# A change to a kernel

A Trainium2 kernel in raw Bass. Each change is traced through the code before it is run; then its result is given, and at the end why.

## The inputs

From the reference program:

~~~python
D_MODEL = 1024
BATCH = 1
SEQ = 256
DEPTH = 2
DEC_BATCH = 8
DEC_SEQ = 8
PAST_LEN = 2048
PAGE_SIZE = 128
HEAD_DIM = 64
N_HEADS = 8
N_KV_HEADS = 2
GROUP = N_HEADS // N_KV_HEADS
ATTN_DIM = N_HEADS * HEAD_DIM
KV_DIM = N_KV_HEADS * HEAD_DIM
WINDOW = 128
ATTN_SCALE = HEAD_DIM ** -0.5
CONV_DIM = 256
CONV_WIDTH = 3
N_MEM = 256
MEM_HEADS = 4
MEM_DIM = MEM_HEADS * HEAD_DIM
N_BRANCH = 3
IN_DIM = ATTN_DIM + 2 * KV_DIM + 3 * CONV_DIM + MEM_DIM + N_BRANCH * D_MODEL
D_FF = 2816
N_EXPERTS = 8
TOP_K = 2
N_DENSE = (DEPTH + 1) // 2
N_MOE = DEPTH // 2
ALPHA = (2 * DEPTH) ** 0.25
BETA = (8 * DEPTH) ** -0.25
LN_EPS = 1e-5
kernel_name = "hybrid_swa_sink_shortconv_memxattn_moe_deepnorm_step"
~~~

The reference program's inputs, by name, type and shape:

~~~text
x_prompt: float32 [1, 256, 1024]
x_sample: float32 [8, 8, 1024]
mem_prompt: float32 [1, 256, 1024]
cache_win_k: float32 [2, 8, 128, 2, 64]
cache_win_v: float32 [2, 8, 128, 2, 64]
cache_conv: float32 [2, 8, 2, 256]
cache_mem_k: float32 [2, 8, 256, 4, 64]
cache_mem_v: float32 [2, 8, 256, 4, 64]
w_in: float32 [2, 1024, 4864]
conv_w: float32 [2, 3, 256]
sink: float32 [2, 8]
p_attn: float32 [2, 512, 1024]
p_conv: float32 [2, 256, 1024]
p_mem: float32 [2, 256, 1024]
w_o: float32 [2, 1024, 1024]
w_mem_k: float32 [2, 1024, 256]
w_mem_v: float32 [2, 1024, 256]
ln1_g: float32 [2, 1024]
ln1_b: float32 [2, 1024]
ln2_g: float32 [2, 1024]
ln2_b: float32 [2, 1024]
ffn_w_gate: float32 [1, 1024, 2816]
ffn_w_up: float32 [1, 1024, 2816]
ffn_w_down: float32 [1, 2816, 1024]
router_w: float32 [1, 1024, 8]
router_b: float32 [1, 8]
exp_w_gate: float32 [1, 8, 1024, 2816]
exp_w_up: float32 [1, 8, 1024, 2816]
exp_w_down: float32 [1, 8, 2816, 1024]
~~~

## The kernel

This version passes the check below. Parts that the changes do not touch are left out, as marked.

~~~python
from contextlib import ExitStack
import concourse.bass as bass
from concourse import mybir
F32 = mybir.dt.float32
F32R = mybir.dt.float32r
BF16 = mybir.dt.bfloat16
I32 = mybir.dt.int32
U32 = mybir.dt.uint32
ALU = mybir.AluOpType
ACT = mybir.ActivationFunctionType
AX = mybir.AxisListType.X
P = 128
D = 1024
KD = D // P
# ... lines 15 to 18 left out
T = NP + NS
HD = 64
NEG = -1.0e30
SCALE = HD ** -0.5
ALPHA = 4 ** 0.25
# ... lines 24 to 29 stand in the diff
UNIT = 2048
RING = 6
HI_RING = 3
HALVES = (slice(0, UNIT // 2), slice(UNIT // 2, UNIT))
RING_MOE = 11
AHEAD = HI_RING - 1
# ... lines 36 to 40 left out
          + [3840 + 256 * i for i in range(4)]
          + [1792 + 256 * i for i in range(4)])
def layer_units(l):
    z = [("z", l, i) for i in range(19)]
# ... lines 45 to 51 stand in the diff
UNIT_OF = {u: n for n, u in enumerate(STREAM)}
HIDDEN = [(512 * h, min(512, FF - 512 * h)) for h in range(6)]
def matrix_units(kind, first, halves):
    units = []
    for h in range(first, first + halves):
        at, width = HIDDEN[h]
        units += [(kind, at, width, k, UNIT // width) for k in range(0, KD, UNIT // width)]
# ... lines 59 to 70 left out
MOE_FIRST = RING_MOE - 3
# ... lines 72 to 108 left out
def beside_units():
    after = {0: [], 1: [("event", "memk", 0, 0)], 3: []}
# ... lines 111 to 118 left out
    order = {"pv": 0, "event": 1, "scores": 2}
    for w in after:
        after[w].sort(key=lambda x: 3 if x[0] == "event" and x[1] != "probs" else order[x[0]])
# ... lines 122 to 127 left out
for _u in layer_units(0):
# ... lines 129 to 134 left out
    else:
        OUTS += [("wo", 2 * _u[2]), ("wo", 2 * _u[2] + 1)]
OUT_NO = {o: n for n, o in enumerate(OUTS)}
OUT_SIGNAL, _mid = {}, 0
for _k, _u in enumerate(layer_units(0)):
    _n = {"z": 2, "wo": 2, "pattn": 4, "pconv": KD, "pmem": KD}[_u[0]]
    for _m in range(_n):
        _mid += _m < _n - 1
        OUT_SIGNAL[OUTS[len(OUT_SIGNAL)]] = (_k, _m == _n - 1, _mid)
# ... lines 144 to 149 stand in the diff
        end = nc.sbuf_usable_end
        place = {"at": base}
        def at(name, shape, dt, offset):
            words = 1
            for s in shape[1:]:
                words *= s
            assert offset + 4 * words <= end, (name, offset + 4 * words - end)
            return nc.alloc_sbuf_tensor_at(name, shape, dt, offset=offset)
        def take(name, shape, dt=F32):
# ... lines 159 to 164 left out
        def sem(name):
            return ctx.enter_context(nc.semaphore(name))
        ring_at = place["at"]
        raw = [at(f"raw{s}", [P, UNIT], F32, ring_at + 4 * UNIT * s) for s in range(RING)]
        low = [at(f"low{s}", [P, UNIT], F32R, ring_at + 4 * UNIT * s) for s in range(RING)]
        place["at"] = ring_at + 4 * UNIT * RING
        high = [take(f"high{s}", [P, UNIT], F32R) for s in range(HI_RING)]
# ... lines 172 to 175 left out
        mean_of = take("mean_of", [P, P])
# ... lines 177 to 183 left out
        eps = take("eps", [P, 1])
        std_at = place["at"]
        std = take("std", [P, T])
# ... lines 187 to 198 left out
        mix_at = place["at"]
        gate = take("gate", [P, KD, T])
        sq_dense = at("sq_dense", [P, KD, T], F32, mix_at)
# ... lines 202 to 227 left out
        xstage = at("xstage", [P, 3, D], F32, mix_at)
        mstage = at("mstage", [P, 2, D], F32, mix_at + 12288)
        mTh = at("mTh", [P, KD, NP], F32R, oah_at)
        mTl = at("mTl", [P, KD, NP], F32R, oah_at + 8192)
        mtok = at("mtok", [P, 2, 2, 256], F32, mix_at + 36864)
        vstage = at("vstage", [76, P], F32, mix_at + 40960)
        hTh = at("hTh", [P, 22, T], F32R, mix_at)
# ... lines 235 to 240 stand in the diff
        xsam = take("xsam", [P, D], F32R)
        xel = take("xel", [P, KD, 2 * P], F32R)
        acc = take("acc", [P, 3, D])
# ... lines 244 to 246 left out
        ygh = take("ygh", [P, 2, D], F32R)
# ... lines 248 to 285 left out
        raw_moe = raw + [at(f"raw{s}", [P, UNIT], F32, ext_at + 4 * UNIT * (s - RING))
                         for s in range(RING, RING_MOE)]
        gain = at("gain", [P, D], F32, ring_at + 4 * UNIT)
        shift = at("shift", [P, D], F32, ring_at + 4 * UNIT + 4 * D)
        low_moe = low + [at(f"low{s}", [P, UNIT], F32R, ext_at + 4 * UNIT * (s - RING))
                         for s in range(RING, RING_MOE)]
        ps = ctx.enter_context(nc.psum_tensor("ps", [P, 8, 512], F32))
# ... lines 293 to 298 stand in the diff
        unit_done = sem("unit_done")
        zeroed = sem("zeroed")
        ld_x = [sem(f"ld_x{t}") for t in range(3)]
# ... lines 302 to 333 left out
        ld_memk = sem("ld_memk")
        ld_memv = sem("ld_memv")
        ld_wink = sem("ld_wink")
# ... lines 337 to 343 stand in the diff
        std_done = sem("std_done")
        rstd_done = sem("rstd_done")
        normed = sem("normed")
# ... lines 347 to 351 left out
        ff_h = sem("ff_h")
        ff_hi = sem("ff_hi")
        ff_lo = sem("ff_lo")
        down_mm = sem("down_mm")
# ... lines 356 to 400 left out
        START = [(bank, k % 3, 4 * (k // 3)) for k, bank in enumerate((2, 3, 4, 5, 6, 7))]
# ... lines 402 to 411 left out
        def attention_out(j):
# ... lines 413 to 422 left out
            if kind == "smem":
                for a in range(2):
                    for p in range(2):
                        h = slice(64 * a, 64 * a + 64)
                        src = ps[h, 3, 128 * p:128 * p + 128].rearrange("p (b c) -> p b c", c=32)[
# ... lines 428 to 436 left out
        def unit_source(u):
# ... lines 438 to 444 left out
            if kind == "pconv":
                return A["p_conv"][l].rearrange("(k p) n -> p k n", p=P)
            if kind == "pmem":
                return A["p_mem"][l].rearrange("(k p) n -> p k n", p=P)
            if kind == "wo":
                return A["w_o"][l].rearrange("(k p) n -> p k n", p=P)[:, :, 256 * i:256 * i + 256]
            if kind == "fg":
                return A["ffn_w_gate"][0].rearrange("(k p) n -> p k n", p=P)[:, :, 256 * i:256 * i + 256]
# ... lines 453 to 459 stand in the diff
        def _(sp):
            for t in range(2):
                sp.dma_start(xstage[:, t, :], A["x_prompt"][0, 128 * t:128 * t + 128, :]).then_inc(ld_x[t], 16)
            sp.dma_start(xstage[0:64, 2, :], A["x_sample"].rearrange("b t d -> (b t) d")).then_inc(ld_x[2], 16)
            for h in range(2):
                ks = slice(4 * h, 4 * h + 4)
                sp.dma_start(tiled(raw[0], 256)[:, ks], unit_source(STREAM[0])[:, ks]).then_inc(ld_first[h], 16)
            for n, u in enumerate(STREAM):
                if n == 0:
                    continue
                if n == 1:
                    for t in range(2):
                        sp.dma_start(mstage[:, t, :], A["mem_prompt"][0, 128 * t:128 * t + 128, :]).then_inc(ld_mem, 16)
                s = n % RING
                if n >= RING:
                    sp.wait_ge(unit_done, n - RING + 1)
                if u[0] == "pattn":
                    rows = A["p_attn"][u[1]].rearrange("(a g d) n -> a d g n", a=2, g=4)
                    for a in range(2):
                        sp.dma_start(tiled(raw[s], 512)[64 * a:64 * a + 64],
# ... lines 480 to 486 stand in the diff
                unit = EXPERT[m % NX]
                s = (m + MOE_FIRST) % RING_MOE
                if unit[0] == "d":
                    i = unit[1]
                    src = A["exp_w_down"][0][expert(e), 256 * i:256 * i + 256, :]
                    sp.dma_start(tiled(raw_moe[s], D), src.rearrange("o (k p) n -> p (o k) n", p=P)).then_inc(ld[s], 16)
                    return
                kind, at, width, k, nk = unit
                src = A["exp_w_gate" if kind == "g" else "exp_w_up"][0][expert(e), P * k:P * (k + nk), at:at + width]
                sp.dma_start(tiled(raw_moe[s], width), src.rearrange("o (k p) n -> p (o k) n", p=P)).then_inc(ld[s], 16)
            def pair_of_experts(step):
                experts = [(step * 2 + i) % NE for i in range(3)]
                for m in range(2, NPAIR + 2):
                    sp.wait_ge(unit_done, step * NPAIR + (N_DENSE - RING_MOE + m + 1))
                    expert_unit(experts[m // NX], m)
            sp.wait_ge(pv_mm, 2 * NJ)
            sp.wait_ge(tr_mm, 2 * N_EVENTS)
            for m in range(2):
                expert_unit(0, m)
            sp.wait_ge(unit_done, N_DENSE)
            sp.wait_ge(dma_mid, 16 * (8 + 20 * 2))
            for step in range(PAIRS - 1):
                pair_of_experts(step)
            sp.wait_ge(rt_total, 1)
# ... lines 511 to 513 left out
            sp.wait_ge(unit_done, total * NPAIR + (N_DENSE - RING_MOE + 5))
            for buf, name in ((gain, "ln2_g"), (shift, "ln2_b")):
                sp.dma_start(buf[:, :], A[name][1:2, :].to_broadcast([P, D])).then_inc(ld_gb, 16)
            for t, (t0, tn) in enumerate(TILES):
                sp.wait_ge(fin_cp, t + 1)
                dst = (O["y_prompt"][0, t0:t0 + tn, :] if t < 2
                       else O["y_sample"].rearrange("b t d -> (b t) d"))
                sp.dma_start(dst, yout[0:tn, t, :]).then_inc(dma_y, 16)
            sp.wait_ge(dma_y, 16 * 3)
        @block.gpsimd
        def _(pool):
            steps = [0]
            def link(ins):
                steps[0] += 1
                ins.then_inc(pchain, 1)
                pool.wait_ge(pchain, steps[0])
# ... lines 530 to 532 left out
            pool.memset(mean_of[:, :], 1.0 / D).then_inc(const, 1)
# ... lines 534 to 538 left out
            pool.memset(eps[:, :], EPS).then_inc(const, 1)
# ... lines 540 to 543 left out
            for i, name in enumerate(("ln1_g", "ln1_b", "ln2_g", "ln2_b")):
                pool.dma_start(vstage[16 * i:16 * i + 16, :],
                               A[name].rearrange("l (k p) -> (l k) p", p=P)).then_inc(ld_vec, 16)
            pool.dma_start(vstage[64:76, :], A["conv_w"].rearrange("l w (k p) -> (l w k) p", p=P)).then_inc(ld_vec, 16)
# ... lines 548 to 555 left out
            pool.wait_ge(ld[UNIT_OF[MEM_UNITS[-1]]], 16)
            load_mem_k(0, 0)
            load_mem_v(0, 0)
            for l in range(2):
                pool.dma_start(sink_p[:, l, :], A["sink"][l:l + 1, :].to_broadcast([P, 8])).then_inc(ld_const, 16)
                for kv in range(2):
                    for b in range(4):
                        pool.dma_start(
                            sink_s[32 * b:32 * b + 32, l, kv:kv + 1],
                            A["sink"][l, 4 * kv:4 * kv + 4].unsqueeze(1).to_broadcast([4, 8]).unsqueeze(2)
                        ).then_inc(ld_const, 16)
            for i, (buf, name) in enumerate(((mtok, "mem_k_prompt"), (mv, "mem_v_prompt"))):
                for l in range(2):
                    pool.wait_ge(mem_cp, 2 * i + l + 1)
# ... lines 570 to 579 stand in the diff
                if l == 0:
                    for c in range(2):
                        for name, out in (("cache_win_k", "win_k_sample"), ("cache_win_v", "win_v_sample")):
                            pool.dma_start(O[out][c, :, 0:P - TS].rearrange("b j h d -> b (j h d)"),
                                           A[name][c, :, TS:P].rearrange("b j h d -> b (j h d)")).then_inc(dma_out, 16)
# ... lines 585 to 587 left out
                pool.dma_start(wstage[:, :, :], A["cache_win_k"][l].rearrange("b j h d -> j b (h d)")).then_inc(ld_wink, 16)
# ... lines 589 to 591 left out
                pool.dma_start(win_v[:, :, :], A["cache_win_v"][l].rearrange("b j h d -> j b (h d)")).then_inc(ld_winv, 16)
# ... lines 593 to 600 left out
                pool.dma_start(O["conv_prompt"][l, 0], uout[0:2, :]).then_inc(dma_mid, 16)
                pool.dma_start(O["conv_sample"][l].rearrange("b r c -> (b r) c"), uout[2:18, :]).then_inc(dma_mid, 16)
                if l == 0:
                    pool.wait_ge(tr_mm, e0 + EVENT_NO[("wink", 0, 0)] + 1)
# ... lines 605 to 610 stand in the diff
            pool.dma_start(rb[:, :], A["router_b"][0:1, :].rearrange("o e -> e o")).then_inc(ld_const, 16)
            link(pool.memset(ones[:, :], 1.0))
            link(pool.memset(slot[:, :, :].bitcast(F32), 0.0))
            link(pool.memset(ygh[:, :, :].bitcast(F32), 0.0))
# ... lines 615 to 624 left out
        def _(act):
            def hi(n):
                if n >= N_DENSE:
                    hi_moe(0, n - N_DENSE)
                    return
# ... lines 630 to 636 stand in the diff
                act.wait_ge(unit_done, step * NPAIR + (N_DENSE + m - HI_RING + 1))
                act.activation(high[(N_DENSE + m) % HI_RING][:, :], raw_moe[s][:, :], ACT.Copy).then_inc(hi_done, 1)
            def start_part(k):
                act.wait_ge(start_tr, k + 1)
                bank, t, f = START[k]
                t0, tn = TILES[t]
                src = ps[:, bank, :].rearrange("p (f t) -> p f t", t=P)[:, :, 0:tn]
                act.activation((xh if k < X_STARTS else mTh)[:, f:f + 4, t0:t0 + tn], src, ACT.Copy).then_inc(start_hi, 1)
            for h, done in ((0, first_hi), (1, hi_done)):
# ... lines 646 to 648 left out
                act.activation(high[0][:, HALVES[h]], raw[0][:, HALVES[h]], ACT.Copy).then_inc(done, 1)
            hi(1)
            act.wait_ge(const, CONSTS)
            def memory():
                for k in range(X_STARTS, len(START)):
                    start_part(k)
                for n, u in enumerate(MEM_UNITS):
                    hi(UNIT_OF[u] + AHEAD)
                    if n in (1, 2):
                        l = n - 1
                        act.wait_ge(mkT_tr, l + 1)
                        act.activation(mkT[:, l, :, :], ps[:, 4 + l, :].rearrange("p (a m) -> p a m", m=256),
                                       ACT.Copy).then_inc(mkT_cp, 1)
            def event_copy(l, e):
                kind, g, r = e
                act.wait_ge(tr_mm, l * N_EVENTS + EVENT_NO[e] + 1)
                if kind == "memk":
                    act.activation(mem_kT[:, 2 * r:2 * r + 2, :, :],
                                   ps_tr[:, :, :].rearrange("p b (a m) -> p b a m", m=256), ACT.Copy).then_inc(tr_cp, 1)
                elif kind == "kvtok":
# ... lines 669 to 672 left out
                    act.activation(uext[:, :, NP + 2:].rearrange("p f (b t) -> p f b t", t=TS + 2)[:, :, :, 0:2],
                                   ps_tr[:, 0, 384:416].rearrange("p (f b r) -> p f b r", f=2, r=2),
                                   ACT.Copy).then_inc(tr_cp, 1)
# ... lines 676 to 693 left out
            def exps(l, j):
# ... lines 695 to 703 left out
                for g in range(n):
                    src, scale = (sc, 1.0) if win else (ps_sc, SCALE)
                    last = act.activation(sc[:, g, 0:w], src[:, g, 0:w], ACT.Exp, bias=small[:, 8 + g:9 + g],
                                          scale=scale, accum_out=small[:, 16 + g:17 + g])
# ... lines 708 to 715 left out
            def z_copy(l, f):
                n = l * len(OUTS) + OUT_NO[("z", f)]
                wait_out(act, l, ("z", f))
                src = ps[:, n % 3, 0:T]
# ... lines 720 to 730 left out
                elif f < 2:
# ... lines 732 to 734 left out
                    for a in range(2):
                        h = slice(64 * a, 64 * a + 64)
                        last = act.activation(qm_diag[h, p, :, (2 * p + a) * 8:(2 * p + a) * 8 + 8],
                                              src[h, NP:T].rearrange("p (b t) -> p b t", t=8), ACT.Copy)
                else:
                    g = (f - 14) % 8
                    if f >= 22:
                        act.wait_ge(merge_done, l * len(MERGES)
# ... lines 743 to 758 stand in the diff
                    out, done = (xh, xh_done) if split else (x, x_done)
                    act.activation(out[:, f, :], sq[:, f, :], ACT.Identity, scale=g, bias=b).then_inc(done, 1)
            def mixer(l):
                units = layer_units(l)
                for i, u in enumerate(units):
                    n = UNIT_OF[u]
                    hi(n + AHEAD)
                    if u[0] == "z":
                        z_copy(l, 2 * u[2])
                        z_copy(l, 2 * u[2] + 1)
                        if u[2] == 7:
                            act.wait_ge(conv_done, l + 1)
                            act.activation(och[:, :, :], hbc[:, 4:6, :], ACT.Copy).then_inc(och_done, 1)
# ... lines 772 to 778 left out
                        else:
                            exps(l, work[1])
                    if u[0] == "pattn":
# ... lines 782 to 787 stand in the diff
                for half in range(2):
                    hi(UNIT_OF[("fg" if half == 0 else "fu", 0, i)] + AHEAD)
                    if half == 0 and i >= 1:
                        act.wait_ge(ff_h, i)
                        act.activation(hTh[:, 2 * i - 2:2 * i, :], hfull[:, (i - 1) % 2, :, :], ACT.Copy).then_inc(ff_hi, 1)
                    if half == 1:
                        act.wait_ge(unit_done, UNIT_OF[("fg", 0, i)] + 1)
                        if i >= 2:
                            act.wait_ge(ff_h, i - 1)
# ... lines 797 to 804 stand in the diff
            def xtok_hi(k):
                t, half = k % 3, slice(512 * (k // 3), 512 * (k // 3) + 512)
                act.wait_ge(xt_mm, k + 1)
                if t < 2:
                    act.activation(xtokh[:, t, half], ps[:, XT_BANK[k], :], ACT.Copy).then_inc(xt_hi, 1)
                else:
                    act.activation(xsam[:, half], ps[:, XT_BANK[k], :], ACT.Copy).then_inc(xt_hi, 1)
            def gathered(first, c, bank=7):
                act.wait_ge(gath_mm, first + (c + 1))
                act.activation(xeh[:, 2 * c:2 * c + 2, :], ps[:, bank, :].rearrange("p (f s) -> p f s", s=2 * P),
                               ACT.Copy).then_inc(xe_hi, 1)
            def hidden_hi(at, h):
                tiles = HIDDEN[h][1] // P
                act.wait_ge(e_tr, at + (h + 1))
                act.activation(heh[:, HID_TILE[h]:HID_TILE[h] + tiles, :],
                               ps[:, 6, 0:P * tiles].rearrange("p (f s) -> p f s", s=P), ACT.Copy).then_inc(e_hi, 1)
            act.wait_ge(rt_mm, 1)
            act.wait_ge(ld_const, CONST_LOADS + 32)
            act.activation(logitT[:, :], ps[0:NE, 0, 0:T], ACT.Identity, bias=rb[:, 0:1]).then_inc(rt_bias, 1)
# ... lines 824 to 827 left out
            def residual(k):
                half = slice(512 * (k // 3), 512 * (k // 3) + 512)
                act.wait_ge(xt_lo, k + 1)
                act.activation(acc[:, k % 3, half], ps[:, XT_BANK[k], :], ACT.Copy, scale=ALPHA).then_inc(acc_cp, 1)
# ... lines 832 to 838 left out
            act.activation(row_f[:, 2:3], eps[:, 0:1], ACT.Copy).then_inc(e_silu, 1)
            def pair_of_experts(step):
                act.activation(row_f[:, 3:4], eps[:, 0:1], ACT.Silu)
                for m in range(NPAIR):
# ... lines 843 to 852 left out
                    if n == NX - 1:
                        act.wait_ge(unit_done, step * NPAIR + (N_DENSE + m + 1))
                        act.wait_ge(slot_cp, step * 3 + 3)
                        act.activation(ygh[:, j, :], ps[:, 0:2, :].rearrange("p b n -> p (b n)"), ACT.Copy,
                                       scale=gs[:, j:j + 1]).then_inc(y_hi, 1)
# ... lines 858 to 864 left out
            def total_of(t):
                act.wait_ge(acc_done, 2 * t + 2)
                act.activation(yout[:, t, :], acc[:, t, :], ACT.Copy, accum_out=stat[:, t, 0:1]).then_inc(sum_done, 1)
            def deviation(t):
# ... lines 869 to 872 left out
                act.activation(stat[:, t, 3:4], stat[:, t, 2:3], ACT.Sqrt, scale=1.0 / D, bias=eps[:, 0:1]).then_inc(sdev_done, 1)
# ... lines 874 to 880 left out
        def _(dve):
            links = [0]
            def link(ins):
                links[0] += 1
                ins.then_inc(chain, 1)
                dve.wait_ge(chain, links[0])
            def lo_moe(step, m):
                s = (m + MOE_FIRST) % RING_MOE
                dve.wait_ge(hi_done, step * NPAIR + (N_DENSE + m + 1))
                dve.tensor_tensor(low_moe[s][:, :], raw_moe[s][:, :],
                                  high[(N_DENSE + m) % HI_RING][:, :].bitcast(F32), ALU.subtract).then_inc(lo_done, 1)
            def lo(n):
                if n >= N_DENSE:
# ... lines 894 to 901 stand in the diff
                src = ps[:, bank, :].rearrange("p (f t) -> p f t", t=P)[:, :, 0:tn]
                high_part, low_part = (xh, xl) if k < X_STARTS else (mTh, mTl)
                dve.wait_ge(start_hi, k + 1)
                dve.tensor_tensor(low_part[:, f:f + 4, t0:t0 + tn], src,
                                  high_part[:, f:f + 4, t0:t0 + tn].bitcast(F32), ALU.subtract).then_inc(start_lo, 1)
            for h, (before_it, done) in enumerate(((first_hi, first_lo), (hi_done, lo_done))):
# ... lines 908 to 910 left out
                dve.tensor_tensor(low[0][:, HALVES[h]], raw[0][:, HALVES[h]],
                                  high[0][:, HALVES[h]].bitcast(F32), ALU.subtract).then_inc(done, 1)
            lo(1)
            def memory():
                for k in range(X_STARTS, len(START)):
                    start_part(k)
                for n, u in enumerate(MEM_UNITS):
                    lo(UNIT_OF[u] + AHEAD)
                    dve.wait_ge(unit_done, UNIT_OF[u] + 1)
# ... lines 920 to 930 left out
            for bg in range(2):
                first, last_key = row_f[:, 2:3], row_f[:, 3:4]
# ... lines 933 to 989 left out
            def conv(l):
# ... lines 991 to 1006 left out
                dve.tensor_tensor(c_gate[:, :, :], c_gate[:, :, :], b_gate, ALU.mult).then_inc(conv_done, 1)
# ... lines 1008 to 1012 left out
            def merge(l, kind, f):
                n = l * len(OUTS) + OUT_NO[(kind, f)]
                wait_out(dve, l, (kind, f))
                if kind == "pconv":
                    dve.scalar_tensor_tensor(merged[:, f, :], gate[:, f, :], 1.0, ps[:, n % 3, 0:T],
                                             ALU.add, ALU.mult).then_inc(merge_done, 1)
                else:
                    link(dve.scalar_tensor_tensor(gate[:, f, :], gate[:, f, :], 1.0, ps[:, n % 3, 0:T], ALU.add, ALU.mult))
                    dve.tensor_tensor(merged[:, f, :], merged[:, f, :], gate[:, f, :], ALU.add).then_inc(merge_done, 1)
            def merged_lo(l, f):
# ... lines 1023 to 1043 stand in the diff
                        dve.wait_ge(xh_done, KD * L + f)
                        dve.tensor_tensor(xl[:, f - 1, :], x[:, f - 1, :], xh[:, f - 1, :].bitcast(F32),
                                          ALU.subtract).then_inc(xl_done, 1)
                    if vec is not None and f < KD:
                        dve.wait_ge(normed, KD * L + f + 1)
                        dve.tensor_scalar(x[:, f, :], sq[:, f, :], vecs[:, vec + f:vec + f + 1],
                                          vecs[:, vec + 16 + f:vec + 17 + f], ALU.mult, ALU.add).then_inc(x_new, 1)
            def mixer(l):
                pending = None
                for i, u in enumerate(layer_units(l)):
# ... lines 1054 to 1072 left out
                    if u == ("z", l, 8):
                        dve.wait_ge(och_done, l + 1)
                        dve.tensor_tensor(ocl[:, :, :], hbc[:, 4:6, :], och[:, :, :].bitcast(F32), ALU.subtract).then_inc(ocl_done, 1)
# ... lines 1076 to 1081 left out
                    for work in SLOTS.get(i, ()):
                        if work[0] == "pv":
                            o_low(l, work[1])
                        elif work[0] == "scores":
# ... lines 1086 to 1091 stand in the diff
            layer_norm(0, 0)
            def ffn_low(i):
                dve.wait_ge(ff_hi, i + 1)
                dve.tensor_tensor(hTl[:, 2 * i:2 * i + 2, :], hfull[:, i % 2, :, :],
                                  hTh[:, 2 * i:2 * i + 2, :].bitcast(F32), ALU.subtract).then_inc(ff_lo, 1)
            for i in range(NBLK):
                lo(UNIT_OF[("fg", 0, i)] + AHEAD)
                if i >= 1:
                    ffn_low(i - 1)
                lo(UNIT_OF[("fu", 0, i)] + AHEAD)
                dve.wait_ge(ff_silu, i + 1)
                dve.wait_ge(unit_done, UNIT_OF[("fu", 0, i)] + 1)
                if i >= 2:
                    dve.wait_ge(ff_lo, i - 1)
# ... lines 1106 to 1119 stand in the diff
            dve.wait_ge(x_done, KD)
            dve.memset(pos[:, :, :], 1.0e6)
            dve.memset(gates[:, :, :], 0.0)
            def xtok_lo(k):
                t, half = k % 3, slice(512 * (k // 3), 512 * (k // 3) + 512)
                dve.wait_ge(xt_hi, k + 1)
                if t < 2:
                    dve.tensor_tensor(xtokl[:, t, half], ps[:, XT_BANK[k], :], xtokh[:, t, half].bitcast(F32),
                                      ALU.subtract).then_inc(xt_lo, 1)
                else:
                    dve.tensor_tensor(xsam[64:128, half], ps[64:128, XT_BANK[k], :], xsam[64:128, half].bitcast(F32),
                                      ALU.subtract).then_inc(xt_lo, 1)
# ... lines 1132 to 1136 left out
            dve.tensor_tensor(pair[:, :, 0:1], top[:, :, 1:2], top[:, :, 0:1], ALU.subtract).then_inc(rt_diff, 1)
# ... lines 1138 to 1251 left out
            def centre(t):
                dve.wait_ge(mean_done, t + 1)
                dve.scalar_tensor_tensor(yout[:, t, :], acc[:, t, :], stat[:, t, 1:2], gain[:, :], ALU.add, ALU.mult
                                         ).then_inc(fin_g, 1)
# ... lines 1256 to 1276 left out
        def _(pe):
            def product(out, wh, wl, ah, al, first, last):
                pe.matmul(out, wh, ah, start=first, stop=False)
                pe.matmul(out, wl, ah, start=False, stop=False)
                return pe.matmul(out, wh, al, start=False, stop=last)
# ... lines 1282 to 1284 left out
            def start_part(k):
                bank, t, f0 = START[k]
# ... lines 1287 to 1296 left out
            def memory():
# ... lines 1298 to 1301 left out
                for n, u in enumerate(MEM_UNITS):
                    wh, wl = weights(UNIT_OF[u])
# ... lines 1304 to 1441 left out
            def free_bank(l, q):
# ... lines 1443 to 1445 left out
                if kind == "z":
                    pe.wait_ge(z_cp, l * 38 + f + 1)
                elif kind == "wo":
# ... lines 1449 to 1454 stand in the diff
                    if n == 0:
                        pe.wait_ge(first_lo, 1)
                        wh, wl = high[0], low[0]
                    else:
                        wh, wl = weights(n)
                    if u[0] in ("z", "wo"):
# ... lines 1461 to 1474 left out
                    if side_by_side:
                        qs = [OUT_NO[tile] for tile in tiles]
                        for k in range(KD):
                            if n == 0 and k % 4 == 0:
                                pe.wait_ge(start_lo, 3 * (k // 4) + 3)
                            if n == 0 and k == KD // 2:
                                pe.wait_ge(lo_done, 1)
# ... lines 1482 to 1493 left out
                    for m, tile in enumerate(() if side_by_side else tiles):
                        q = OUT_NO[tile]
                        free_bank(l, q)
                        for k in range(kn):
                            c = slice(width * k + 128 * m, width * k + 128 * m + 128)
                            last = product(ps[:, (l * len(OUTS) + q) % 3, 0:T], wh[:, c], wl[:, c],
# ... lines 1500 to 1505 stand in the diff
                    for work in SLOTS.get(i, ()):
                        if work[0] == "pv":
                            values(l, work[1])
                        elif work[0] == "event":
# ... lines 1510 to 1533 stand in the diff
                    wh, wl = weights(n)
                    if i >= 2 and half == 0:
                        pe.wait_ge(ff_h, i - 1)
                    order = [(m, k) for m in range(2) for k in range(KD)]
                    if i == 0 and half == 0:
                        order.sort(key=lambda mk: mk[1])
                    for m, k in order:
                        if i == 0 and half == 0 and m == 0:
                            pe.wait_ge(xl_done, k + 1)
                        c = slice(256 * k + 128 * m, 256 * k + 128 * m + 128)
# ... lines 1544 to 1566 stand in the diff
                last = pe.matmul(ps[0:NE, 0, 0:T], rw[:, k, :], x[:, k, :], start=k == 0, stop=k == KD - 1)
            last.then_inc(rt_mm, 1)
            def turn(bank, cols, columns, tn, eye):
                last = pe.transpose(ps[0:tn, bank, cols], columns, eye)
                if tn < P:
                    last = pe.matmul(ps[tn:P, bank, cols], columns, eye, start=True, stop=True)
# ... lines 1573 to 1596 left out
            def gather(c, bank=7):
                for f in range(2):
                    cols = slice(P * (2 * c + f), P * (2 * c + f) + P)
# ... lines 1600 to 1628 left out
            def pair_of_experts(step):
                for m in range(NPAIR):
# ... lines 1631 to 1634 left out
                    wh, wl = high[(N_DENSE + m) % HI_RING], low_moe[(m + MOE_FIRST) % RING_MOE]
# ... lines 1636 to 1649 left out
                    else:
                        kind, col, width, k0, nk = unit
# ... lines 1652 to 1731 left out
def kernel(**inputs):
# ... lines 1733 to 1737 left out
    arrays, A, O = {}, {}, {}
    for name in _INS:
        a = _np.ascontiguousarray(inputs[name])
        arrays[f"in_{name}_dram"] = a
        A[name] = nc.dram_tensor(f"in_{name}_dram", a.shape, _mybir.dt.from_np(a.dtype), kind="ExternalInput").ap()
    for name, shape in _OUTS:
        O[name] = nc.dram_tensor(f"out_{name}_dram", shape, _mybir.dt.float32, kind="ExternalOutput").ap()
# ... lines 1745 to 1747 left out
~~~

## The check

Each version is built for the chip and then run in the instruction-level simulator with its race detector on. The run must end, and the outputs must be finite and agree with the reference within bounds. A version can fail by a data race, a semaphore race, a deadlock, NaN or inf, wrong values, a read of memory that it has not written, or a refusal by the build. The simulator fills memory that was never written with NaN and refuses most reads of bytes that still belong to an earlier tile.

## Change 1, to the kernel above

~~~diff
--- before.py
+++ after.py
@@ -24,6 +24,9 @@
 EPS = 1e-5
 FF = 2816
 NBLK = FF // 256
+KF = FF // P
+DOWN_K = ((0, 8), (8, 16), (16, KF))
+NDOWN = 4 * len(DOWN_K)
 NE = 8
 ROUNDS = 3
 PAIRS = NE // 2
@@ -45,7 +48,7 @@
     return (z[0:11] + [("pconv", l, 0)] + z[11:15] + [("pmem", l, 0)] + z[15:19]
             + [("pattn", l, i) for i in range(2)] + [("wo", l, i) for i in range(4)])
 def ffn_units():
-    return [(k, 0, i) for i in range(NBLK) for k in ("fg", "fu")] + [("fd", 0, i) for i in range(NBLK)]
+    return [(k, 0, i) for i in range(NBLK) for k in ("fg", "fu")] + [("fd", 0, i) for i in range(NDOWN)]
 MEM_UNITS = [(k, l, 0) for k in ("mk", "mv") for l in range(2)]
 STREAM = layer_units(0)[:1] + MEM_UNITS + layer_units(0)[1:] + ffn_units() + layer_units(1)
 N_DENSE = len(STREAM)
@@ -144,6 +147,9 @@
 OUT_MIDS = _mid
 MERGES = [o for o in OUTS if o[0] in ("pconv", "pmem", "pattn")]
 MERGE_NO = {o: n for n, o in enumerate(MERGES)}
+def columns(n):
+    kind, _, i = STREAM[n]
+    return slice(0, 256 * (DOWN_K[i % 3][1] - DOWN_K[i % 3][0]) if kind == "fd" else UNIT)
 def build_trunk(nc, A, O):
     with ExitStack() as ctx:
         base = (nc.sbuf_base + 63) // 64 * 64
@@ -235,6 +241,10 @@
         hTl = at("hTl", [P, 22, T], F32R, mix_at + 4 * 22 * T)
         silu = at("silu", [P, 2, 2, T], F32, mix_at + 8 * 22 * T)
         hfull = at("hfull", [P, 2, 2, T], F32, mix_at + 8 * 22 * T + 16 * T)
+        stats_at = (mix_at + 4 * KD * T, mix_at + 8 * 22 * T)
+        stats = [at(f"stats{i}", [P, 7, T], F32, stats_at[i]) for i in range(2)]
+        S1, S2, SQ, SHIFT, MU = 0, 1, 2, 4, 5
+        MUSQ = 6
         place["at"] = scratch_at
         xtokh = take("xtokh", [P, 2, D], F32R)
         xtokl = take("xtokl", [P, 2, D], F32R)
@@ -293,6 +303,7 @@
         ps_sc = ps[:, 4:6, :].rearrange("p b (s w) -> p (b s) w", w=256)
         ps_tr = ps[:, 6:8, :]
         MEAN, VAR = 4, 5
+        DOWN_BANK = (4, 5, 6, 7, 0, 1, 2, 3)
         ld = [sem(f"loaded{s}") for s in range(RING_MOE)]
         hi_done = sem("hi_done")
         lo_done = sem("lo_done")
@@ -337,7 +348,15 @@
         ld_winv = sem("ld_winv")
         ld_conv = sem("ld_conv")
         resid = sem("resid")
+        first_mm = sem("first_mm")
+        first_cp = sem("first_cp")
+        shifted = sem("shifted")
+        ahead = sem("ahead")
+        summed = sem("summed")
+        sq_summed = sem("sq_summed")
         mean_mm = sem("mean_mm")
+        mean_cp = sem("mean_cp")
+        var_done = sem("var_done")
         centered = sem("centered")
         squared = sem("squared")
         var_mm = sem("var_mm")
@@ -453,7 +472,8 @@
             if kind == "fu":
                 return A["ffn_w_up"][0].rearrange("(k p) n -> p k n", p=P)[:, :, 256 * i:256 * i + 256]
             assert kind == "fd"
-            return A["ffn_w_down"][0][256 * i:256 * i + 256, :].rearrange("(k p) n -> p k n", p=P)
+            k0, k1 = DOWN_K[i % 3]
+            return A["ffn_w_down"][0][P * k0:P * k1, 256 * (i // 3):256 * (i // 3) + 256].rearrange("(k p) n -> p k n", p=P)
         def tiled(buf, width):
             return buf[:, :].rearrange("p (k n) -> p k n", n=width)
         @block.sync
@@ -480,7 +500,7 @@
                                      rows[a, :, :, 512 * u[2]:512 * u[2] + 512]).then_inc(ld[s], 16)
                 else:
                     src = unit_source(u)
-                    sp.dma_start(tiled(raw[s], src.shape[2]), src).then_inc(ld[s], 16)
+                    sp.dma_start(tiled(raw[s], src.shape[2])[:, 0:src.shape[1]], src).then_inc(ld[s], 16)
             def expert(e):
                 return slice(e, e + 1) if isinstance(e, int) else bass.ds(e, 1)
             def expert_unit(e, m):
@@ -570,10 +590,32 @@
                     for t in range(2):
                         pool.dma_start(O[name][l, 0, 128 * t:128 * t + 128].rearrange("m h d -> m (h d)"),
                                        buf[:, l, t, :]).then_inc(dma_mid, 16)
+            def sums(L):
+                st = stats[L % 2]
+                for f in range(1, KD - 1):
+                    if f == 1:
+                        pool.wait_ge(shifted, 2 * L + 2)
+                    else:
+                        pool.wait_ge(resid, KD * L + f + 1)
+                        pool.wait_ge(summed, 6 * L + f - 1)
+                        pool.wait_ge(sq_summed, 6 * L + f - 1)
+                    pool.tensor_tensor(st[:, S1, :], x[:, 0, :] if f == 1 else st[:, S1, :], x[:, f, :], ALU.add
+                                       ).then_inc(summed, 1)
+                    pool.wait_ge(squared, KD * L + f + 1)
+                    pool.tensor_tensor(st[:, S2, :], st[:, SQ if f == 1 else S2, :], st[:, SQ + f % 2, :], ALU.add
+                                       ).then_inc(sq_summed, 1)
+            def centre(L):
+                pool.wait_ge(mean_cp, L + 1)
+                for f in range(KD):
+                    if f == KD - 1:
+                        pool.wait_ge(squared, KD * L + KD)
+                    pool.tensor_tensor(x[:, f, :], x[:, f, :], stats[L % 2][:, MU, :], ALU.subtract).then_inc(centered, 1)
             for l in range(2):
                 e0, j0 = l * N_EVENTS, l * NJ
                 if l == 1:
-                    pool.wait_ge(unit_done, UNIT_OF[("fd", 0, NBLK - 1)] + 1)
+                    sums(1)
+                    centre(1)
+                    pool.wait_ge(unit_done, UNIT_OF[("fd", 0, NDOWN - 1)] + 1)
                     pool.memset(qm_diag[:, :, :, :], 0.0).then_inc(zeroed, 1)
                     pool.memset(uext[:, :, :], 0.0).then_inc(zeroed, 1)
                 pool.dma_start(ustage[:, :], A["cache_conv"][l].rearrange("b r c -> (b r) c")).then_inc(ld_conv, 16)
@@ -605,6 +647,8 @@
                     load_mem_k(1, 0)
                     pool.wait_ge(pv_mm, j0 + 4)
                     load_mem_v(1, 0)
+                sums(2 * l)
+                centre(2 * l)
                 pool.wait_ge(dma_mid, 16 * (8 + 20 * (l + 1)))
             pool.wait_ge(unit_done, N_DENSE)
             pool.dma_start(rw[:, :, :], A["router_w"][0].rearrange("(k p) e -> p k e", p=P)).then_inc(ld_const, 16)
@@ -630,7 +674,7 @@
                 act.wait_ge(ld[n % RING], LD_VALUE[n])
                 if n >= HI_RING:
                     act.wait_ge(unit_done, n - HI_RING + 1)
-                act.activation(high[n % HI_RING][:, :], raw[n % RING][:, :], ACT.Copy).then_inc(hi_done, 1)
+                act.activation(high[n % HI_RING][:, columns(n)], raw[n % RING][:, columns(n)], ACT.Copy).then_inc(hi_done, 1)
             def hi_moe(step, m):
                 s = (m + MOE_FIRST) % RING_MOE
                 act.wait_ge(ld[s], step * LDX_STEP + (LD_BASE[s] + 16 * (m // RING_MOE + 1)))
@@ -743,16 +787,25 @@
                                     + MERGE_NO[("pconv" if f < 30 else "pmem", g)] + 1)
                     last = act.activation(gate[:, g, :], src, ACT.Tanh, scale=0.5)
                 last.then_inc(z_cp, 1)
+            def first_mean(L):
+                act.wait_ge(first_mm, L + 1)
+                act.activation(stats[L % 2][:, SHIFT, :], ps[:, MEAN, 0:T], ACT.Copy, scale=4.0).then_inc(first_cp, 1)
+            def square(L, f):
+                if f < 2:
+                    act.wait_ge(shifted, 2 * L + f + 1)
+                else:
+                    act.wait_ge(resid, KD * L + f + 1)
+                    act.wait_ge(sq_summed, 6 * L + max(f - 2, 1))
+                act.activation(stats[L % 2][:, SQ + f % 2, :], x[:, f, :], ACT.Square).then_inc(squared, 1)
             def layer_norm(L, split, vec):
                 sq = sq_dense
                 if L in (0, 2):
                     act.wait_ge(dma_mid, 16 * (8 + 20 * (L // 2 + 1)))
                 act.activation(row_f[:, 2:3], eps[:, 0:1], ACT.Sqrt)
-                for f in range(KD):
-                    act.wait_ge(centered, KD * L + f + 1)
-                    act.activation(sq[:, f, :], x[:, f, :], ACT.Square).then_inc(squared, 1)
-                act.wait_ge(var_mm, KD * L + KD)
-                act.activation(std[:, :], ps[:, VAR, 0:T], ACT.Sqrt, bias=eps[:, 0:1]).then_inc(std_done, 1)
+                square(L, KD - 2)
+                square(L, KD - 1)
+                act.wait_ge(var_done, L + 1)
+                act.activation(std[:, :], std[:, :], ACT.Sqrt, bias=eps[:, 0:1]).then_inc(std_done, 1)
                 for f in range(KD):
                     act.wait_ge(normed, KD * L + f + 1)
                     g, b = vecs[:, vec + f:vec + f + 1], vecs[:, vec + 16 + f:vec + 17 + f]
@@ -782,6 +835,11 @@
                         for f in range(4 * u[2], 4 * u[2] + 4):
                             act.wait_ge(merge_done, l * len(MERGES) + MERGE_NO[("pattn", f)] + 1)
                             act.activation(xh[:, f, :], merged[:, f, :], ACT.Copy, scale=0.5).then_inc(mh_done, 1)
+                    if u[0] == "wo" and u[2] >= 1:
+                        if u[2] == 1:
+                            first_mean(2 * l)
+                        square(2 * l, 2 * u[2] - 2)
+                        square(2 * l, 2 * u[2] - 1)
             mixer(0)
             layer_norm(0, True, 0)
             for i in range(NBLK):
@@ -797,8 +855,13 @@
                         act.activation(silu[:, i % 2, :, :], ps[:, 4 * (i % 2):4 * (i % 2) + 2, 0:T], ACT.Silu).then_inc(ff_silu, 1)
             act.wait_ge(ff_h, NBLK)
             act.activation(hTh[:, 2 * NBLK - 2:2 * NBLK, :], hfull[:, (NBLK - 1) % 2, :, :], ACT.Copy).then_inc(ff_hi, 1)
-            for i in range(NBLK):
+            for i in range(NDOWN):
                 hi(UNIT_OF[("fd", 0, i)] + AHEAD)
+                if i >= 3 and i % 3 == 0:
+                    if i == 3:
+                        first_mean(1)
+                    square(1, 2 * (i // 3) - 2)
+                    square(1, 2 * (i // 3) - 1)
             layer_norm(1, True, 32)
             mixer(1)
             layer_norm(2, False, 8)
@@ -894,8 +957,9 @@
                     lo_moe(0, n - N_DENSE)
                     return
                 dve.wait_ge(hi_done, n + 1)
-                dve.tensor_tensor(low[n % RING][:, :], raw[n % RING][:, :],
-                                  high[n % HI_RING][:, :].bitcast(F32), ALU.subtract).then_inc(lo_done, 1)
+                cols = columns(n)
+                dve.tensor_tensor(low[n % RING][:, cols], raw[n % RING][:, cols],
+                                  high[n % HI_RING][:, cols].bitcast(F32), ALU.subtract).then_inc(lo_done, 1)
             def start_part(k):
                 bank, t, f = START[k]
                 t0, tn = TILES[t]
@@ -1023,21 +1087,38 @@
                 dve.wait_ge(mh_done, KD * l + f + 1)
                 dve.scalar_tensor_tensor(xl[:, f, :], merged[:, f, :], 0.5, xh[:, f, :].bitcast(F32),
                                          ALU.mult, ALU.subtract).then_inc(ml_done, 1)
+            def shift_first(L):
+                dve.wait_ge(first_cp, L + 1)
+                for f in range(2):
+                    dve.tensor_tensor(x[:, f, :], x[:, f, :], stats[L % 2][:, SHIFT, :], ALU.subtract).then_inc(shifted, 1)
+            def shift_ahead(L, f):
+                dve.scalar_tensor_tensor(x[:, f, :], x[:, f, :], ALPHA, stats[L % 2][:, SHIFT, :], ALU.mult, ALU.subtract
+                                         ).then_inc(ahead, 1)
+            def add_out(L, f, out):
+                if f < 2:
+                    dve.scalar_tensor_tensor(x[:, f, :], x[:, f, :], ALPHA, out, ALU.mult, ALU.add).then_inc(resid, 1)
+                else:
+                    dve.wait_ge(ahead, 6 * L + f - 1)
+                    dve.tensor_tensor(x[:, f, :], x[:, f, :], out, ALU.add).then_inc(resid, 1)
             def residual(l, f):
                 n = l * len(OUTS) + OUT_NO[("wo", f)]
                 wait_out(dve, l, ("wo", f))
-                dve.scalar_tensor_tensor(x[:, f, :], x[:, f, :], ALPHA, ps[:, n % 3, 0:T],
-                                         ALU.mult, ALU.add).then_inc(resid, 1)
+                add_out(2 * l, f, ps[:, n % 3, 0:T])
             def layer_norm(L, vec):
                 dve.wait_ge(mean_mm, L + 1)
-                for f in range(KD):
-                    dve.tensor_tensor(x[:, f, :], x[:, f, :], ps[:, MEAN, 0:T], ALU.subtract).then_inc(centered, 1)
+                st = stats[L % 2]
+                dve.tensor_copy(st[:, MU, :], ps[:, MEAN, 0:T]).then_inc(mean_cp, 1)
+                dve.wait_ge(mean_cp, L + 1)
+                link(dve.tensor_tensor(st[:, MUSQ, :], st[:, MU, :], st[:, MU, :], ALU.mult))
+                dve.wait_ge(var_mm, L + 1)
+                dve.tensor_tensor(std[:, :], ps[:, VAR, 0:T], st[:, MUSQ, :], ALU.subtract).then_inc(var_done, 1)
                 dve.wait_ge(std_done, L + 1)
                 dve.reciprocal(std[:, :], std[:, :]).then_inc(rstd_done, 1)
                 dve.wait_ge(rstd_done, L + 1)
                 sq = sq_dense
                 for f in range(KD + 1):
                     if f < KD:
+                        dve.wait_ge(centered, KD * L + f + 1)
                         dve.tensor_tensor(sq[:, f, :], x[:, f, :], std[:, :], ALU.mult).then_inc(normed, 1)
                     if vec is not None and f >= 1:
                         dve.wait_ge(x_new, KD * L + f)
@@ -1086,6 +1167,11 @@
                             scores(l, work[1])
                             pending = work[1]
                     if u[0] == "wo":
+                        if u[2] == 1:
+                            shift_first(2 * l)
+                        if u[2] >= 1:
+                            shift_ahead(2 * l, 2 * u[2])
+                            shift_ahead(2 * l, 2 * u[2] + 1)
                         residual(l, 2 * u[2])
                         residual(l, 2 * u[2] + 1)
             mixer(0)
@@ -1106,14 +1192,19 @@
                 dve.tensor_tensor(hfull[:, i % 2, :, :], silu[:, i % 2, :, :],
                                   ps[:, 4 * (i % 2) + 2:4 * (i % 2) + 4, 0:T], ALU.mult).then_inc(ff_h, 1)
             ffn_low(NBLK - 1)
-            for i in range(NBLK):
+            for i in range(NDOWN):
                 lo(UNIT_OF[("fd", 0, i)] + AHEAD)
-            for k, f in enumerate((4, 5, 6, 7, 0, 1, 2, 3)):
-                if k < KD - 1:
-                    dve.wait_ge(down_mm, k + 1)
-                else:
-                    dve.wait_ge(unit_done, UNIT_OF[("fd", 0, NBLK - 1)] + 1)
-                dve.scalar_tensor_tensor(x[:, f, :], x[:, f, :], ALPHA, ps[:, f, 0:T], ALU.mult, ALU.add).then_inc(resid, 1)
+                p, part = divmod(i, 3)
+                if part == 0 and p >= 1:
+                    if p == 1:
+                        shift_first(1)
+                    shift_ahead(1, 2 * p)
+                    shift_ahead(1, 2 * p + 1)
+                if part == 2:
+                    dve.wait_ge(down_mm, p + 1)
+                    add_out(1, 2 * p, ps[:, DOWN_BANK[2 * p], 0:T])
+                    dve.wait_ge(unit_done, UNIT_OF[("fd", 0, i)] + 1)
+                    add_out(1, 2 * p + 1, ps[:, DOWN_BANK[2 * p + 1], 0:T])
             layer_norm(1, 32)
             mixer(1)
             layer_norm(2, None)
@@ -1449,6 +1540,23 @@
                     pe.wait_ge(resid, 16 * l + f + 1)
                 else:
                     pe.wait_ge(merge_done, l * len(MERGES) + MERGE_NO[(kind, f)] + 1)
+            def mean_tile(bank, tile, first, last):
+                return pe.matmul(ps[:, bank, 0:T], mean_of[:, :], tile, start=first, stop=last)
+            def first_mean(L):
+                pe.wait_ge(resid, KD * L + 2)
+                for f in range(2):
+                    last = mean_tile(MEAN, x[:, f, :], f == 0, f == 1)
+                last.then_inc(first_mm, 1)
+            def layer_norm(L):
+                st, f = stats[L % 2], KD - 1
+                pe.wait_ge(summed, 6 * L + 6)
+                mean_tile(MEAN, st[:, S1, :], True, False)
+                pe.wait_ge(sq_summed, 6 * L + 6)
+                mean_tile(VAR, st[:, S2, :], True, False)
+                pe.wait_ge(resid, KD * L + KD)
+                mean_tile(MEAN, x[:, f, :], False, True).then_inc(mean_mm, 1)
+                pe.wait_ge(squared, KD * L + KD)
+                mean_tile(VAR, st[:, SQ + f % 2, :], False, True).then_inc(var_mm, 1)
             def mixer(l):
                 for i, u in enumerate(layer_units(l)):
                     n = UNIT_OF[u]
@@ -1500,6 +1608,8 @@
                                            ah[:, k, :], al[:, k, :], k == 0, k == kn - 1)
                         if m < len(tiles) - 1:
                             last.then_inc(out_mm, 1)
+                        if m == 0 and u == ("wo", l, 1):
+                            first_mean(2 * l)
                     last.then_inc(unit_done, 1)
                     if n == 0:
                         memory()
@@ -1510,24 +1620,9 @@
                             event(l, work[1:])
                         else:
                             scores(l, work[1])
-            def mean_tile(f, first, last):
-                return pe.matmul(ps[:, MEAN, 0:T], mean_of[:, :], x[:, f, :], start=first, stop=last)
-            def variance(L):
-                sq = sq_dense
-                for f in range(KD):
-                    pe.wait_ge(squared, KD * L + f + 1)
-                    pe.matmul(ps[:, VAR, 0:T], mean_of[:, :], sq[:, f, :], start=f == 0, stop=f == KD - 1
-                              ).then_inc(var_mm, 1)
-            def layer_norm(L, order):
-                for k, f in enumerate(order):
-                    pe.wait_ge(resid, KD * L + k + 1)
-                    last = mean_tile(f, k == 0, k == KD - 1)
-                last.then_inc(mean_mm, 1)
-                variance(L)
-            DOWN = (4, 5, 6, 7, 0, 1, 2, 3)
             pe.wait_ge(const, CONSTS)
             mixer(0)
-            layer_norm(0, range(KD))
+            layer_norm(0)
             for i in range(NBLK):
                 for half, kind in enumerate(("fg", "fu")):
                     n = UNIT_OF[(kind, 0, i)]
@@ -1544,23 +1639,26 @@
                         last = product(ps[:, 4 * (i % 2) + 2 * half + m, 0:T], wh[:, c], wl[:, c],
                                        xh[:, k, :], xl[:, k, :], k == 0, k == KD - 1)
                     last.then_inc(unit_done, 1)
-            for i in range(NBLK):
+            for i in range(NDOWN):
                 n = UNIT_OF[("fd", 0, i)]
                 wh, wl = weights(n)
-                pe.wait_ge(ff_lo, i + 1)
-                for k in range(2):
-                    for f in DOWN:
-                        if i == 0 and k == 0 and f in (4, 0):
-                            pe.wait_ge(ff_h, NBLK - 1 if f == 4 else NBLK)
-                        c = slice(D * k + 128 * f, D * k + 128 * f + 128)
-                        last = product(ps[:, f, 0:T], wh[:, c], wl[:, c], hTh[:, 2 * i + k, :], hTl[:, 2 * i + k, :],
-                                       i == 0 and k == 0, i == NBLK - 1 and k == 1)
-                        if i == NBLK - 1 and k == 1 and f != DOWN[-1]:
-                            last.then_inc(down_mm, 1)
+                p, (k0, k1) = i // 3, DOWN_K[i % 3]
+                pe.wait_ge(ff_lo, k1 // 2)
+                if i % 3 == 0 and p in (0, 2):
+                    pe.wait_ge(ff_h, NBLK - 1 if p == 0 else NBLK)
+                for f in (2 * p, 2 * p + 1):
+                    for k in range(k0, k1):
+                        c = slice(256 * (k - k0) + 128 * (f % 2), 256 * (k - k0) + 128 * (f % 2) + 128)
+                        last = product(ps[:, DOWN_BANK[f], 0:T], wh[:, c], wl[:, c], hTh[:, k, :], hTl[:, k, :],
+                                       k == 0, k == KF - 1)
+                    if f % 2 == 0 and k1 == KF:
+                        last.then_inc(down_mm, 1)
+                    if i == 3 and f % 2 == 0:
+                        first_mean(1)
                 last.then_inc(unit_done, 1)
-            layer_norm(1, DOWN)
+            layer_norm(1)
             mixer(1)
-            layer_norm(2, range(KD))
+            layer_norm(2)
             pe.wait_ge(ld_const, CONST_LOADS + 32)
             for k in range(KD):
                 pe.wait_ge(x_done, k + 1)
~~~

### Trace

1. Hunks in order.
   - Constants: `KF` = 22, `NDOWN` = 12. `ffn_units` gets 12 `fd` units in place of 11. `columns(n)` gives the valid width of a unit.
   - `stats[0]`, `stats[1]`: seven [P, T] slots each, placed over the `mix_at` area. `DOWN_BANK` is added.
   - Eight semaphores: `first_mm`, `first_cp`, `shifted`, `ahead`, `summed`, `sq_summed`, `mean_cp`, `var_done`.
   - sync: the `fd` source is now a 256-column panel, loaded into a ring slot or, for the short one, into part of it.
   - gpsimd: `sums` and `centre`.
   - act: `first_mean`, `square`, and a shortened `layer_norm`.
   - vector: `shift_first`, `shift_ahead`, `add_out`; variance becomes E[x²] − mu².
   - tensor: new mean and variance matmuls, and the down projection reordered by column pair.

2. Down units. `DOWN_K` widths are 8, 8 and 6, so a unit fills 2048, 2048 or 1536 columns. The load writes `tiled(raw[s], 256)[:, 0:6]` for the short one. Are stale columns read? The split uses `columns(n)`, and the largest PE slice is 256*5+128 to 1536. No. For other units `[:, 0:src.shape[1]]` keeps the previous extent.

3. Renumbering. `N_DENSE` grows from 91 to 92. The waits use `n - RING + 1`, `n - HI_RING + 1` and `N_DENSE + m`, all symbolic, and `high[(N_DENSE + m) % HI_RING]` is the same expression on act, vector and PE. MoE slots start at `MOE_FIRST` = 8, independent of `N_DENSE`, and sync waits `unit_done, N_DENSE` before the third load. `LD_VALUE` and `LD_BASE` are built in unprinted lines.

4. Down operands. Unit 0 waits `ff_lo, k1 // 2` = 4 and reads hT tiles 0–7; unit 1 waits 8 and unit 2 waits 11. These cover tiles 0–7, 8–15 and 16–21. Banks: pair 0 uses 4, 5; pair 1 uses 6, 7; pair 2 uses 0, 1; pair 3 uses 2, 3. FFN block 9 left banks 4–7 (`ff_h` ≥ 10, waited at p = 0) and block 10 left banks 0–3 (`ff_h` ≥ 11, waited at p = 2). Each f owns a bank, with `start` at k = 0 and `stop` at k = 21, so the PSUM rule that one group's first matmul clears a whole bank's bits harms no other open group.

5. Does `first_mean(1)` destroy a live bank? It writes bank 4 in unit 3 after f = 2 and waits `resid` ≥ 10. The vector engine gives 9 and 10 at i = 2 by reading banks 4 and 5 after `down_mm` 1 and that unit's `unit_done`. Bank 4 is free. At `layer_norm`, bank 4 restarts after `summed` 12, which follows `first_cp` through `shifted`. Bank 5 was released by `resid` 10.

6. Could that wait deadlock? PE unit 3 needs the split of fd3, done at vector i = 1. Vector i = 2 does `lo(fd4)`, needing act's `hi(fd4)`, which needs unit fd1 only. Then `resid` 10 arrives, PE runs `first_mean`, act at i = 3 has finished `hi(fd5)` (needs fd2) and copies the shift, and the vector engine at i = 3 passes `lo(fd5)` and then `first_cp`. Later, act i = 6 does `hi(fd8)` after unit 5, and `square(1, 2)` needs `resid` 11 from vector i = 5. Last: vector i = 11 does `lo` after act's `hi`, which needs only unit fd10. No cycle.

7. Same question in the mixer. PE in wo 1 waits `resid` 2 after tile m = 0; the vector engine provides it after wo 0, whose `lo(wo2)` needs only `hi(wo2)`. Act at wo 1 runs `hi(wo3)` before `first_mean`, so vector's `lo(wo3)` is not blocked. This needs wo to take the loop that is not `side_by_side`; that condition is not printed.

8. `sums` by hand, L = 0. f = 1: wait `shifted` 2, S1 = x0 + x1; wait `squared` 2, S2 = slot 2 + slot 3. f = 2: `resid` 3, `summed` 1, `sq_summed` 1, adds slot 2. f = 6: `resid` 7, `summed` 5, `squared` 7. That gives six increments, matching the 6 * L bases. Slot reuse: `square` f = 2 and 3 wait `sq_summed` 1, f = 4 waits 2, f = 7 waits 5; each previous reader is done. PE then adds x7 and slot 3, so all eight tiles are counted once. The waits on `summed` and `sq_summed` order each gpsimd add after the previous add of its sum.

9. Shift arithmetic. `mean_of` is 1/D over two tiles, times 4.0: the mean of 256 features. Tiles 0 and 1 are shifted after the sum, tiles 2–7 by `x * ALPHA - SHIFT` before `out` is added; `ahead` 6 * L + f − 1 gives 1 for f = 2 and 6 for f = 7. Layer normalization is unaffected by the shift. Variance subtracts the square of the shifted mean, so it agrees.

10. `centre` overwrites x. Are all readers finished? `mean_cp` follows `mean_mm`, which includes PE's read of x7 and `summed` 6. Squares 0–6 were waited by `sums` itself, and f = 7 waits `squared` 8. The vector engine reads x only after `centered`. Closed.

11. Operand legality. Each vector instruction has at most one PSUM input; gpsimd touches SBUF only; the sum operands are F32 like `mean_of`. The MU read waits `mean_cp`, and the MUSQ write goes through `link`, as same-engine data needs a semaphore by the Trainium skill's VectorE page. `std` is written by vector, rooted by act after `var_done`, then inverted after `std_done`.

12. The old act wait on `dma_mid` came before all `sq` and `std` writes. Does it still protect? Squares 6 and 7 follow it, and `mean_mm`, `var_mm`, the `std` write and the `normed` writes follow those. Slots 0–4 of `stats[0]` are written earlier, at bytes 10240 to 16640 of the mix area. What lies there past `gate` is declared in unprinted lines; z-stage buffers feeding `merged` are dead by wo 1, since wo 0 consumed every tile of `xh` and `xl`. A DMA source there would be exposed.

13. `stats[1]` spans bytes 56320 to 65280, over `silu` and `hfull` (ending 66560). First write is after `first_mm` in unit 3; PE waited `ff_lo` 11 in unit 2, after the last read of `hfull`. Closed. At the other end gpsimd leaves `centre(1)` and runs `memset(qm_diag)` and `memset(uext)` with no wait on `var_done`, while PE may still read slot 3 and vector slots 5 and 6. This matters only if those buffers lie there, which is not printed.

14. For L = 0, `stats[0]` is later covered by hTh tiles 8–14. Those writes follow `ff_h`, hence FFN matmuls, hence `xl_done`, hence `centered` and `normed`: every reader is done.

15. Weighing: the printed counts, banks, splits and arithmetic all close. The riskiest new access is the placing of `stats` over the mix area; for `silu` and `hfull` the line `pe.wait_ge(ff_lo, k1 // 2)` closes it. A data race from hidden placements is the leading alternative, then a deadlock. Forecast: the version should pass.

Verdict before the run: it passes the check (chance of passing: 73 in 100).

### Result

The version passed the check. It also gave the right result on a Trainium2 chip.

## Why change 1 passed

A near version failed with a data race:

~~~text
RaceCondition: Single-core race (core 0)
WRITE(x_64) without proper synchronization with prior op READ(x_64) which is Activation instruction #191, but this WRITE is only synchronized with Activation instructions through #190.
Prior Instruction I-1927 : ACT Activation wait:S[sq_summed]>=5 out=[dt.float32@stats0_121_set+960:[[2240, 128], [1, 320]]] in=[dt.float32@x_64_set+2240:[[2560, 128], [1, 320]], 0, 1, 0] func=ActivationFunctionType.Square  update:S[squared]++1
[cut]
~~~

From that version to this one:

~~~diff
--- before.py
+++ after.py
@@ -608,4 +608,6 @@
                 pool.wait_ge(mean_cp, L + 1)
                 for f in range(KD):
+                    if f == KD - 1:
+                        pool.wait_ge(squared, KD * L + KD)
                     pool.tensor_tensor(x[:, f, :], x[:, f, :], stats[L % 2][:, MU, :], ALU.subtract).then_inc(centered, 1)
             for l in range(2):
~~~

The tightest place is `centre`, where Pool subtracts the mean from `x` in place while other engines may still be reading it. `mean_cp` orders it behind the matmul that reads tile 7, and `sums` has already waited for squares 0 to 6: its last trip, f = 6, waits `KD * L + f + 1` = 7. Square 7 is in neither chain. PE issues the `mean_mm` matmul after `sq_summed` 6, which needs only seven squares, and waits for the eighth only before its last `VAR` matmul.

The line that orders it is `pool.wait_ge(squared, KD * L + KD)`, at f = 7 in `centre`. The near version lacks only that wait. Its message names the reader: an ACT Square of `x_64_set+2240`, tile 7 at 320 elements a tile, into `stats0_121_set+960`, slot 3, waiting `sq_summed` 5, so L = 0. The write was synchronized only through Activation #190, and the read is #191. That the unnamed writer is Pool's subtract on `x[:, 7, :]` is likely.

The rule, from the message: an overwrite must be ordered after every earlier read of the bytes. The near version's failure on a chip is not run.

The trace in hindsight. Step 10 decided it: squares 0 to 6 through `sums`, "f = 7 waits `squared` 8".

Two statements are false. Step 10, "reads x only after `centered`": `shift_first`, `shift_ahead` and `add_out` read `x` earlier, and those reads are finished before `mean_mm`. Step 12 says `mean_mm` follows "Squares 6 and 7": it follows square 6 through `sq_summed` 6 but not square 7, which is exactly the gap in the near version. The `dma_mid` order still holds through square 6.

Steps 3, 7, 12 and 13 rested on left-out lines. The pass settles, for the simulator, the doubts about `side_by_side`, the mix area and the early memsets.

To carry over. When a reduction is split so that its last tile bypasses the chain that covered the others, and the operand is then overwritten in place, list every reader of that last tile and find the wait that covers each one; here `mean_cp` covered the matmul but not the square.
